# A change to a kernel

A Trainium2 kernel in raw Bass. Each change is traced through the code before it is run; then its result is given, and at the end why.

## The inputs

From the reference program:

~~~python
D_MODEL = 1024
BATCH = 1
SEQ = 256
DEPTH = 2
GRID_W = 64
ROPE_THETA = 10000.0
EPS = 1e-6
Q_BLOCK = 128
MLA_HEADS = 8
MLA_Q_LORA = 256
MLA_KV_LORA = 128
MLA_NOPE = 64
MLA_ROPE = 32
MLA_V = 64
MLA_QK = MLA_NOPE + MLA_ROPE
GQA_HEADS = 8
GQA_KV_HEADS = 2
GQA_HEAD_DIM = 64
POOL_WINDOWS = (2, 4, 8, 16)
POOL_GROUPS = 4
POOL_GROUP = 128
POOL_WIDTH = POOL_GROUPS * POOL_GROUP
N_BRANCH = 3
MLA_OUT = MLA_HEADS * MLA_V
GQA_OUT = GQA_HEADS * GQA_HEAD_DIM
D_FF = 2816
CONV_W = 3
IN_SIZES = (MLA_Q_LORA, MLA_KV_LORA, MLA_ROPE,
            GQA_HEADS * GQA_HEAD_DIM, GQA_KV_HEADS * GQA_HEAD_DIM, GQA_KV_HEADS * GQA_HEAD_DIM,
            POOL_WIDTH, N_BRANCH * D_MODEL)
IN_WIDTH = (MLA_Q_LORA + MLA_KV_LORA + MLA_ROPE
            + (GQA_HEADS + 2 * GQA_KV_HEADS) * GQA_HEAD_DIM
            + POOL_WIDTH + N_BRANCH * D_MODEL)
N_MIXERS = 4
HEAD_DIM = 64
N_HEADS = D_MODEL // HEAD_DIM
ROT_DIM = HEAD_DIM // 4
ROPE_THETA_2 = 500000.0
N_HEADS_DIL = 8
def setup_inputs(seed=0):
    out = dict(first_inputs(seed))
    for name, value in second_inputs(seed + 1).items():
        if name != "x":
            out[name + "_2"] = value
    return out
def setup_inputs(seed=0):
    import zlib
    import numpy as np
    out = dict(_drawn_inputs(seed))
    spreads = {}
    factors = {'mla_q_norm_g': 5.753,
     'mla_kv_norm_g': 3.21,
     'mla_q_head_g': 5.183,
     'mla_k_head_g': 4.9,
     'gqa_q_head_g': 5.758,
     'gqa_k_head_g': 5.49,
     'ffn_conv_b': 4.636,
     'g_ple_2': 30.18}
    for name, (base, spread) in spreads.items():
        noise = np.random.default_rng([zlib.crc32(name.encode()), seed]).standard_normal(out[name].shape)
        drawn = base * np.exp(spread * noise) if base else spread * noise
        out[name] = __import__('jax').numpy.asarray(drawn.astype(out[name].dtype))
    for name, factor in factors.items():
        out[name] = (out[name] * factor).astype(out[name].dtype)
    return out
~~~

## The kernel

This version passes the check below. Parts that the changes do not touch are left out, as marked.

~~~python
from contextlib import ExitStack
import numpy as np
import concourse.bass as bass
from concourse import mybir
F32 = mybir.dt.float32
F32R = mybir.dt.float32r
I32 = mybir.dt.int32
ALU = mybir.AluOpType
ACT = mybir.ActivationFunctionType
AXIS_X = mybir.AxisListType.X
P = 128
SEQ = 256
TT = SEQ // P
D = 1024
# ... lines 15 to 18 left out
MLA_QK = NOPE + ROPE
GQA_H, GQA_KV, HD = 8, 2, 64
# ... lines 21 to 29 left out
DIL_N = 2 * P + 2 * P
PLE = 256
GRID_W = 64
PANEL = 512
UNIT = 1024
# ... lines 35 to 44 left out
def panels_of(first, last, width=PANEL):
# ... lines 46 to 88 left out
SKEWED = 4
BY_HALVES = ("dil_out", "out")
def weight_units():
    units, loads, at = [], [], 0
    for name, layer, source, rows, panels in weight_plan():
        kts = rows // P
        own = []
        for n, panel in enumerate(panels):
# ... lines 97 to 100 left out
            for k0 in first + list(range(len(first), kts, step)):
                nk = 1 if k0 in first else min(step, kts - k0)
# ... lines 103 to 154 left out
def constants():
# ... lines 156 to 175 left out
    order, parts = dilated_order(), []
# ... lines 177 to 187 left out
KTS = {p[0]: p[3] // P for p in weight_plan()}
# ... lines 189 to 191 left out
STAGE_MIX, STAGE_FFN = (0, 2), (1, 3)
STAGE_SB, STAGE_DIL = 4, 7
STAGE_FF, STAGE_PLE = (5, 8), (6, 9)
# ... lines 195 to 228 left out
class Plan:
# ... lines 230 to 232 left out
        self.units, self.loads, self.total = weight_units()
# ... lines 234 to 250 left out
    def add(self, *step):
        self.steps.append(step)
    def after(self, units, what):
        self.due.append([units, what])
    def prefetch(self, n, last=None):
# ... lines 256 to 296 left out
        units = self.own_units(name, l)[:SKEWED]
# ... lines 298 to 336 left out
    def post_normed(self, g, name, l, units, into, take, extra, fill=None):
# ... lines 338 to 357 left out
        add = self.add
# ... lines 359 to 402 left out
    def first_pass(self, name, l):
        units = self.own_units(name, l)[-SKEWED:]
# ... lines 405 to 409 left out
    def mixing(self, l):
        g = STAGE_MIX[l]
        add = self.add
# ... lines 413 to 500 left out
        self.whole("out", l, None, SKEWED)
        units = self.first_pass("out", l)
# ... lines 503 to 509 left out
        turns, last = self.turns(g, 0), units[-1] + SKEWED
        self.cap = last - 2
# ... lines 512 to 515 left out
        self.cap = last - 1
# ... lines 517 to 522 left out
        self.cap = last
        self.late_low.add(last)
# ... lines 525 to 534 left out
        add("split_low", last)
        self.cap = last + 1
# ... lines 537 to 552 left out
    def stick_breaking(self):
        add, g, n_pairs = self.add, STAGE_SB, SB_H // 2
# ... lines 555 to 558 left out
        product = self.linear("sb_out", 0, None, SKEWED)
# ... lines 560 to 586 left out
    def second_ffn(self, l):
        add = self.add
# ... lines 589 to 594 left out
        self.whole("ff_out", l, self.y_panel(STAGE_PLE[l]), SKEWED + 1)
# ... lines 596 to 602 left out
            add("take_gate", l, panel)
            if l + 1 == DEPTH:
                add("store", panel)
            elif panel:
                self.half_done(STAGE_DIL, 1)
            else:
                self.after(2, lambda: self.half_done(STAGE_DIL, 0))
        self.post_normed(STAGE_PLE[l], "ff_out", l, self.first_pass("ff_out", l), "ple_gate", take_gate, (("keep", l),),
                         lambda: embed(1))
        if l + 1 < DEPTH:
            self.whole("ple_gate", l, take_gate)
            return
# ... lines 615 to 626 stand in the diff
        self.after(5, lambda: add("dil_scales"))
        def turn_late():
            if late:
                add("dil_turn", *late.pop())
        def take(panel):
            add("take_dt", panel // 2, panel % 2)
            turn_late()
            late.append((panel // 2, panel % 2))
        self.whole("dil_qk", 0, take)
        values = self.linear("dil_values", 0, lambda hp: add("take_dv", hp))
        product = self.own_units("dil_out", 0)
        next(values)
# ... lines 639 to 683 left out
        self.eng, self.own, self.n, self.met = eng, own, 0, {}
    def wait_ge(self, sem, value):
        if self.met.get(sem.name, 0) < value:
            self.met[sem.name] = value
            self.eng.wait_ge(sem, value)
# ... lines 689 to 704 left out
class Kernel:
# ... lines 706 to 708 left out
        self.units, self.loads = self.plan.units, self.plan.loads
        self.sems = {}
        self.memory()
    def sem(self, name):
        if name not in self.sems:
            self.sems[name] = self.ctx.enter_context(self.nc.semaphore(name))
        return self.sems[name]
    def at(self, *step):
        return self.plan.place[step]
    def panel_done(self, q, name, l, panel):
        q.wait_ge(self.sem("w_used"), self.plan.panel_end[name, l, panel])
# ... lines 720 to 724 left out
    def acc(self, name, panel, l=0):
# ... lines 726 to 728 left out
    def memory(self):
        sb = self.sb
        small = (("consts", N_HELD), ("stat", 320), ("minus_half", 32), ("cols", DEPTH * (N_FIRST_COLS + N_SECOND_COLS)),
                 ("rstd_row", SEQ), ("angles", 64), ("dil_tables", 4 * TT * DIL_ROT // 2))
        self.consts, self.stat, self.half, self.cols, self.r_row, self.angles, self.dil_tables = (
# ... lines 734 to 737 left out
        self.x = by_token(sb("residual", TT * D))
        self.junk = [sb(f"squares{i}", PANEL) for i in range(TT)]
        self.diag = self.junk[0][:, 0:TT * P]
        self.rows = sb("rows", D)
        self.raw = [sb(f"w_raw{i}", UNIT) for i in range(RAW_SLOTS)]
        self.wh = [sb(f"w_high{i}", UNIT, F32R) for i in range(SPLIT_SLOTS)]
        self.wl = [sb(f"w_low{i}", UNIT, F32R) for i in range(SPLIT_SLOTS)]
        first = by_part(sb("x_parts", 2 * DK * SEQ, F32R))
        self.scr = sb("scratch", 4 * UNIT)
        psum = self.ctx.enter_context(self.nc.psum_tensor("psum", [P, 8 * PANEL], F32))[:, :]
        self.bank = [psum[:, i * PANEL:(i + 1) * PANEL] for i in range(8)]
        self.slot = [psum[:, 2 * i * PANEL:2 * (i + 1) * PANEL] for i in range(4)]
        self.xn = self.y = by_token(self.scr[:, 0:TT * D])
        self.arriving = by_tile(self.scr[:, 0:DK * SEQ])
        self.mix, self.ffn, self.up_sums = [], [], []
        for l in range(DEPTH):
            self.mix.append(self.mixing_memory(l))
            with ExitStack() as ctx:
                self.ffn.append([by_tile(sb(f"ffn_{i}_{l}", FT * SEQ, F32R, ctx)) for i in ("high", "low")])
# ... lines 757 to 763 left out
        for l in range(DEPTH):
            with ExitStack() as ctx:
                a = [by_tile(sb(f"ff_{i}_{l}", D_FF_2 // P * SEQ, F32R, ctx)) for i in ("high", "low")]
                emb = by_tile(sb(f"ple_turned_{l}", PLE // P * SEQ, F32, ctx))
                e = [by_tile(sb(f"ple_{i}_{l}", 2 * SEQ, F32R, ctx)) for i in ("high", "low")]
                self.ff.append((a, emb, e, by_token(sb(f"ple_up_{l}", TT * D, F32, ctx))))
    def mixing_memory(self, l):
        m = {}
        with ExitStack() as ctx:
            sb = lambda name, floats, dt=F32: self.sb(f"{name}_{l}", floats, dt, ctx)
            m["gates"] = sb("gates", 3 * TT * D)
# ... lines 775 to 785 left out
            m["mixed"] = [by_tile(sb(f"mixed_{i}", DK * SEQ, F32R)) for i in ("high", "low")]
# ... lines 787 to 801 left out
    def stick_memory(self):
        with ExitStack() as ctx:
            sb = lambda name, floats, dt=F32: self.sb(name, floats, dt, ctx)
            self.sb_q, self.sb_k = by_tile(sb("sb_q", DK * SEQ)), by_tile(sb("sb_k", DK * SEQ))
            self.sb_v = by_token(sb("sb_v", TT * D))
            self.sb_out = [by_tile(sb(f"sb_out_{i}", DK * SEQ, F32R)) for i in ("high", "low")]
# ... lines 808 to 810 left out
            self.sb_fails = [[part(sb(f"sb_fail_{what}{i}", 2 * NZ, F32R)) for what in ("high", "low")] for i in range(2)]
# ... lines 812 to 814 left out
    def dilated_memory(self):
        with ExitStack() as ctx:
# ... lines 817 to 822 left out
            self.dil_out = [by_tile(sb(f"dil_out_{i}", 4 * SEQ, F32R)) for i in ("high", "low")]
# ... lines 824 to 835 left out
        at = DEPTH * N_FIRST_COLS + l * N_SECOND_COLS
# ... lines 837 to 846 left out
    def unit_view(self, held, u):
        return held[u["n"] % SPLIT_SLOTS][:, 0:u["w"] * u["nk"]]
# ... lines 849 to 857 left out
    def sync(self, eng):
        q = Queue(eng, None)
        dram, sem = self.dram, self.sem
# ... lines 861 to 866 left out
        for step in self.plan.steps:
# ... lines 868 to 900 left out
            elif kind == "load_positions":
                q.wait_ge(sem("w_used"), self.plan.panel_end["ffn_down", 1, 1])
# ... lines 903 to 908 left out
            elif kind == "load_ff":
                l, = key
                q.wait_ge(sem("y_added"), self.at("y_add", STAGE_FF[l], 1, 1))
                q.wait_ge(sem("w_used"), self.plan.panel_end["dil_out" if l else "sb_out", 0, 1])
# ... lines 913 to 915 left out
                              ).then_inc(sem("small_loaded"), 16)
            elif kind == "load_dil":
                q.wait_ge(sem("w_used"), self.plan.panel_end["ple_gate", 0, 1])
                q.wait_ge(sem("x_gated"), self.at("take_gate", 0, 1))
                eng.dma_start(self.rows, dram["second_rows"][1, 0].partition_broadcast(P)
                              ).then_inc(sem("gains_loaded"), 16)
                at = CONSTS["dil_add"][0]
                n = TT * (DIL_N + SEQ)
                eng.dma_start(self.dil_mask, dram["consts"][:, at:at + n]).then_inc(sem("masks_loaded"), 16)
            elif kind == "store":
                panel, = key
                q.wait_ge(sem("x_gated"), self.at("take_gate", DEPTH - 1, panel))
# ... lines 928 to 937 stand in the diff
        return to_order(out), got if len(got.shape) > 2 else in_order(got)
    def units_of(self, load):
        return max(u["n"] for u in self.units if u["load"] == load) + 1
    def operands(self, u):
        name, l = u["name"], u["layer"]
        if name in ("proj", "gates_early", "gates"):
            return self.features[STAGE_MIX[l]]
        if name == "up_q":
            return self.mix[l]["gqa_out"]
        if name == "up_kv":
            return [a[:, 2:3, :] for a in self.mix[l]["gqa_out"]]
        if name == "branch_gqa":
# ... lines 950 to 977 left out
    def operand_ready(self, q, u, k, t):
        name, l, sem, at = u["name"], u["layer"], self.sem, self.at
        if name in ("proj", "gates_early", "gates") and l == 0:
            q.wait_ge(sem("arrived_low"), k + 1)
        elif name in ("proj", "gates_early", "gates"):
            q.wait_ge(sem("features_low"), at("turn", STAGE_MIX[l], k // 2))
        elif name in ("up_q", "up_kv"):
            q.wait_ge(sem("lora_low"), at("lora", l, 1 if name == "up_kv" else 0))
        elif name in ("branch_gqa", "branch_mla"):
            q.wait_ge(sem("head_low"), at("head_out", l, (0 if name == "branch_gqa" else GQA_H // 2) + k // 2 * 2))
        elif name == "branch_pool":
            q.wait_ge(sem("pool_low"), at("pool_mix", l, k))
        elif name == "out":
            q.wait_ge(sem("merged_low"), at("merge", l, k // 2))
        elif name == "ffn_up":
            q.wait_ge(sem("tokens_low"), at("low_t", STAGE_FFN[l], t, k // 2))
        elif name == "ffn_down":
            q.wait_ge(sem("ffn_low"), at("ffn_split", l, k // 4))
        elif name in ("sb_in", "sb_values"):
            q.wait_ge(sem("features_low"), at("turn", STAGE_SB, k // 2))
        elif name == "sb_out":
            q.wait_ge(sem("sb_low"), at("sb_low", k))
        elif name in ("dil_qk", "dil_values"):
            q.wait_ge(sem("features_low"), at("turn", STAGE_DIL, k // 2))
        elif name == "dil_out":
            q.wait_ge(sem("dil_low"), at("dil_low", k))
        elif name == "ff_in":
            q.wait_ge(sem("tokens_low"), at("low_t", STAGE_FF[l], t, k // 2))
        elif name == "ff_out":
            q.wait_ge(sem("ff_low"), self.ff_panels(l, self.ff_panel(k)))
        elif name == "ple_up":
            q.wait_ge(sem("emb_low"), at("emb", l))
        elif name == "ple_gate":
            q.wait_ge(sem("tokens_low"), at("low_t", STAGE_PLE[l], t, k // 2))
    def tensor(self, eng):
        q = Queue(eng, None)
        sem, at, bank = self.sem, self.at, self.bank
        ident, ones = self.const("ident"), self.const("ones")
        free = {}
        def acquire(*banks):
            for b in banks:
                if b in free:
                    q.wait_ge(*free[b])
        def turn(out, src):
            return eng.transpose(out, src, ident)
        def turn_pairs(src, blocks, rows, banks, taken):
            for n in range(0, blocks, 2):
                b = banks[(n // 2) % len(banks)]
                acquire(b)
# ... lines 1027 to 1035 left out
        for step in self.plan.steps:
            kind, key = step[0], step[1:]
            if kind == "mm":
                u = self.units[key[0]]
                w, kts = u["w"], KTS[u["name"]]
                s = slot_of(u["name"], u["layer"], u["panel"])
                acc = self.slot[s]
                blocks = key[1:] or tuple(range(TT))
                high, low = self.operands(u)
                wh, wl = (self.unit_view(a, u).rearrange("p (k n) -> p k n", n=w) for a in (self.wh, self.wl))
# ... lines 1046 to 1048 left out
                if u["k0"] == 0 and len(blocks) == TT:
                    acquire(2 * s, 2 * s + 1)
                elif u["k0"] == 0:
                    acquire(2 * s + blocks[0])
                if by_feature and u["name"] in WIDE:
                    parts = self.wide_features(u)
                    for j in range(u["nk"]):
                        k = u["k0"] + j
                        self.operand_ready(q, u, k, blocks[-1])
                        for f in range(w // P):
                            eng.matmul(acc[:, f * PANEL:(f + 1) * PANEL], wh[:, j, f * P:(f + 1) * P],
                                       parts[:, k, :, :].rearrange("p s n -> p (s n)"), start=k == 0, stop=False,
                                       skip_group_check=True)
                    for j in range(u["nk"]):
                        k = u["k0"] + j
                        for f in range(w // P):
# ... lines 1065 to 1070 stand in the diff
                    self.operand_ready(q, u, k, blocks[-1])
                    end = k == kts - 1
                    if by_feature:
                        for f in range(w // P):
                            cut = slice(f * P, (f + 1) * P)
                            o = acc[:, f * SEQ:(f + 1) * SEQ]
                            eng.matmul(o, wh[:, j, cut], high[:, k, :], start=k == 0 and f % 2 == 0, stop=False,
                                       skip_group_check=True)
                            eng.matmul(o, wh[:, j, cut], low[:, k, :], start=False, stop=False, skip_group_check=True)
                            d = eng.matmul(o, wl[:, j, cut], high[:, k, :], start=False, stop=end,
                                           skip_group_check=True)
                    else:
                        for t in blocks:
                            cut = slice(t * P, (t + 1) * P)
                            o = acc[:, t * PANEL:t * PANEL + w]
                            eng.matmul(o, high[:, k, cut], wh[:, j, :], start=k == 0, stop=False,
                                       skip_group_check=True)
                            eng.matmul(o, high[:, k, cut], wl[:, j, :], start=False, stop=False,
                                       skip_group_check=True)
                            d = eng.matmul(o, low[:, k, cut], wh[:, j, :], start=False, stop=end,
                                           skip_group_check=True)
                if blocks[-1]:
                    d.then_inc(sem("w_used"), 1)
# ... lines 1094 to 1103 left out
            elif step in self.turned_panels():
# ... lines 1105 to 1109 left out
                acquire(2 * s, 2 * s + 1)
# ... lines 1111 to 1121 left out
            elif kind == "turn":
# ... lines 1123 to 1125 left out
                acquire(b)
# ... lines 1127 to 1132 left out
            elif kind == "turn_t":
# ... lines 1134 to 1140 left out
                acquire(b)
# ... lines 1142 to 1149 left out
            elif kind == "row":
                q.wait_ge(sem("consts_loaded"), 32)
                acquire(7)
# ... lines 1153 to 1158 left out
            elif kind == "lora":
# ... lines 1160 to 1163 left out
                acquire(b)
# ... lines 1165 to 1181 left out
            elif kind in ("mla_turn_k", "mla_turn_q"):
# ... lines 1183 to 1186 left out
                acquire(b)
# ... lines 1188 to 1193 left out
            elif kind == "scores":
# ... lines 1195 to 1209 left out
                for i in range(2):
                    acquire(4 + i)
# ... lines 1212 to 1216 left out
            elif kind == "p_turn":
                l, n = key
                for i in range(2):
                    prob = self.mix[l]["prob"][n % 2][i]
                    q.wait_ge(sem("p_normed"), 2 * (at("p_norm", l, n) - 1) + i + 1)
                    acquire(6 + i)
# ... lines 1223 to 1228 left out
            elif kind == "av":
# ... lines 1230 to 1232 left out
                for pair in (n, n + 1):
                    c = slice((pair - n) * SEQ, (pair - n + 1) * SEQ)
                    for kt in range(TT):
                        for i in range(2):
# ... lines 1237 to 1241 left out
                            d = eng.matmul(bank[6][HD * i:HD * i + HD, c], val,
                                           m["probt"][pair % 2][i][:, kt * SEQ:(kt + 1) * SEQ],
                                           start=kt == 0, stop=kt == TT - 1, skip_group_check=True)
                d.then_inc(sem("headed"), 1)
                free[6] = (sem("head_low"), at("head_out", l, n))
            elif kind == "pool_mix":
# ... lines 1248 to 1251 left out
                acquire(b)
# ... lines 1253 to 1255 left out
            elif kind == "merge":
# ... lines 1257 to 1259 left out
                acquire(b)
# ... lines 1261 to 1270 left out
            elif kind == "sb_a":
# ... lines 1272 to 1275 left out
                acquire(2 * b, 2 * b + 1)
                q.wait_ge(sem("sb_consts_ready"), 1)
                mask = self.sb_tri[:, 3:4, :].to_broadcast([P, 2, P])
                for i in range(2):
                    own = z[:, i, :].rearrange("p (c n) -> p c n", n=P)[:, 0:3:2, :]
                    eng.matmul(own, self.sb_tri[:, 2, :], mask, start=True, stop=False, skip_group_check=True)
                for i in range(2):
                    rows = slice(HD * i, HD * i + HD)
                    eng.matmul(z[:, i, 0:SEQ], self.sb_k[rows, j, 0:P], self.sb_q[rows, j, :], start=False, stop=True,
                               skip_group_check=True)
                    d = eng.matmul(z[:, i, SEQ:NZ], self.sb_k[rows, j, P:SEQ], self.sb_q[rows, j, P:SEQ], start=False,
                                   stop=True, skip_group_check=True)
                d.then_inc(sem("z_ready"), 1)
            elif kind == "sb_c":
# ... lines 1290 to 1292 left out
                for part, fail in enumerate(self.sb_fails[j % 2]):
                    q.wait_ge(sem(("fail_high_ready", "fail_low_ready")[part]), at("sb_b", j))
                    for i in range(2):
                        eng.matmul(z[:, i, 0:NZ], self.sb_tri[:, 0, :], fail[:, i, :], start=False, stop=True,
                                   skip_group_check=True)
                        d = eng.matmul(z[:, i, P:SEQ], self.sb_tri[:, 1, :], fail[:, i, SEQ:NZ], start=False, stop=True,
                                       skip_group_check=True)
                d.then_inc(sem("later_summed"), 1)
                free[2 * b] = free[2 * b + 1] = (sem("logit_ready"), at(*step))
            elif kind == "sb_d":
# ... lines 1303 to 1307 left out
                for i in range(2):
                    h = 2 * j + i
                    o = bank[b][HD * i:HD * i + HD, :]
                    eng.matmul(o[:, 0:SEQ], self.sb_v[:, 0, HD * h:HD * h + HD], w[:, i, 0:SEQ], start=True, stop=True,
                               skip_group_check=True)
# ... lines 1313 to 1322 left out
            elif kind == "dil_scales":
                order = self.dil_mask[:, TT * DIL_N:].rearrange("p (b n) -> p b n", b=TT)
# ... lines 1325 to 1357 left out
            elif kind == "dil_av":
# ... lines 1359 to 1366 left out
                blocks = [(0, 0), (0, 1), (1, t), (2, t)]
# ... lines 1368 to 1384 left out
        kind, key = step[0], step[1:]
# ... lines 1386 to 1403 left out
    def scalar(self, eng):
        q = Queue(eng, self.sem("act_step"))
        sem, at, bank, act = self.sem, self.at, self.bank, eng.activation
        r = [self.stat[:, 4 + t:5 + t] for t in range(TT)]
        def copy_pair(step, banks, rows, out, n, done, scale=1.0):
            q.wait_ge(sem("pair_turned"), self.plan.pair_end[step] - self.plan.pairs(step) + n + 1)
            b = banks[n % len(banks)]
            act(out[0:rows, 2 * n:2 * n + 2, :], bank[b][0:rows, :].rearrange("p (k s) -> p k s", k=2), ACT.Copy,
                scale=scale).then_inc(sem(done), 1)
        def split_high(out, got, done, scale=1.0):
            act(out, got, ACT.Copy, scale=scale).then_inc(sem(done), 1)
# ... lines 1415 to 1417 left out
        for step in self.plan.steps:
            kind, key = step[0], step[1:]
            if kind == "split":
# ... lines 1421 to 1424 left out
                if u["n"] >= SPLIT_SLOTS:
                    q.wait_ge(sem("w_used"), u["n"] - SPLIT_SLOTS + 1)
                act(self.unit_view(self.wh, u), raw, ACT.Copy).then_inc(sem("w_high"), 1)
            elif kind == "constants":
                q.wait_ge(sem("consts_loaded"), 32)
            elif kind == "arrive":
                k, = key
                q.wait_ge(sem(f"x_arrived{k // 2}"), 16)
                act(self.features[STAGE_MIX[0]][0][:, k, :], self.arriving[:, k, :], ACT.Copy,
                    scale=self.gain(STAGE_MIX[0])[:, k:k + 1]).then_inc(sem("arrived_high"), 1)
            elif kind == "turn":
# ... lines 1436 to 1438 left out
                for i in range(2):
                    k = 2 * j + i
                    out, got = self.tokens_of(g, self.features[g][0][:, k, :], bank[b][:, i * SEQ:(i + 1) * SEQ])
                    d = act(out, got, ACT.Copy, scale=gain[:, k:k + 1])
                d.then_inc(sem("features_high"), 1)
            elif kind == "turn_t":
# ... lines 1445 to 1448 left out
                for i in range(2):
                    k = 2 * part + i
                    d = act(self.features[g][0][:, k, t * P:(t + 1) * P], bank[b][:, i * P:(i + 1) * P], ACT.Copy,
                            scale=gain[:, k:k + 1])
                d.then_inc(sem("tokens_high"), 1)
            elif kind == "square_t":
# ... lines 1455 to 1458 left out
                act(self.junk[0], self.x[:, t, half * PANEL:(half + 1) * PANEL], ACT.Square,
                    accum_out=self.stat[:, 2 * half + t:2 * half + t + 1]).then_inc(sem("tokens_squared"), 1)
# ... lines 1461 to 1468 left out
            elif kind == "xn_t":
                g, t = key
                q.wait_ge(sem("tokens_r_ready"), at("rstd_t", g, t))
                act(self.xn[:, t, 0:PANEL], self.x[:, t, 0:PANEL], ACT.Copy, scale=r[t]).then_inc(sem("xn_first"), 1)
# ... lines 1473 to 1475 left out
            elif kind == "take_c":
# ... lines 1477 to 1480 left out
                for t in range(TT):
                    d = act(self.mix[l]["c"][:, t], a[:, t, 0:N_LORA + ROPE], ACT.Copy, scale=r[t])
                d.then_inc(sem("c_taken"), 1)
            elif kind == "take_gq":
                l, = key
                self.panel_done(q, "proj", l, 1)
                a = self.acc("proj", 1).rearrange("p (t h d) -> p t h d", t=TT, d=HD)
                for t in range(TT):
                    d = act(self.mix[l]["gqk"][:, t, 0:GQA_H, :], a[:, t], ACT.Copy, scale=r[t])
                d.then_inc(sem("gq_taken"), 1)
            elif kind == "take_gkv":
# ... lines 1492 to 1494 left out
                a = by_token(self.acc("proj", 2))
                for t in range(TT):
                    act(m["gqk"][:, t, GQA_H:, :], a[:, t, 0:n_k].rearrange("p (h d) -> p h d", d=HD), ACT.Copy,
                        scale=r[t])
                for t in range(TT):
                    d = act(m["gv"][:, t], a[:, t, n_k:2 * n_k], ACT.Copy, scale=r[t])
                d.then_inc(sem("gkv_taken"), 1)
            elif kind == "lora":
# ... lines 1503 to 1506 left out
                for i, k in enumerate((2,) if j else (0, 1)):
                    d = act(self.mix[l]["gqa_out"][0][:, k, :], bank[6 + j][:, i * SEQ:(i + 1) * SEQ], ACT.Copy,
                            scale=gain[:, k:k + 1])
# ... lines 1510 to 1522 left out
            elif kind == "mla_turn_q":
                l, p = key
                q.wait_ge(sem("m_q_turned"), at(*step))
                act(self.mix[l]["qk"][0:MLA_QK, 2 * p:2 * p + 2, :],
                    bank[5][0:MLA_QK, :].rearrange("p (k s) -> p k s", k=2), ACT.Copy,
                    scale=self.first_col(l, "q_head_g")[0:MLA_QK, :]).then_inc(sem("m_q_taken"), 1)
            elif kind == "take_mq":
# ... lines 1530 to 1533 left out
                act(flat[:, :, panel * PANEL:panel * PANEL + w], by_token(self.acc("up_q", panel))[:, :, 0:w],
                    ACT.Copy).then_inc(sem("mq_taken"), 1)
            elif kind == "take_mkv":
# ... lines 1537 to 1539 left out
                a = self.acc("up_kv", panel).rearrange("p (t h d) -> p t h d", t=TT, d=NOPE + MLA_V)
# ... lines 1541 to 1543 left out
            elif kind == "p_exp":
# ... lines 1545 to 1547 left out
                for i in range(2):
                    st, prob = self.head_stat(n, i), self.mix[l]["prob"][n % 2][i]
                    q.wait_ge(sem("max_ready"), 2 * (at("scores", l, n) - 1) + i + 1)
                    for t in range(TT):
                        c = slice(t * SEQ, (t + 1) * SEQ)
                        d = act(prob[:, c], bank[4 + i][:, c], ACT.Exp, bias=st[:, 2 + t:3 + t], scale=-1.0,
# ... lines 1554 to 1567 left out
            elif kind == "gate_sigmoid":
                l, b, i = key
                part = self.gate(l, b, i)
                q.wait_ge(sem("gates_taken"), at("take_gates", l, 5))
                act(part, part, ACT.Sigmoid).then_inc(sem("gate_ready"), 1)
# ... lines 1573 to 1581 left out
            elif kind == "conv_join":
# ... lines 1583 to 1586 left out
                act(self.up_sums[l][panel % 2], self.wide_parts(self.acc("ffn_up", panel))[1], ACT.Copy
                    ).then_inc(sem("low_copied"), 1)
            elif kind == "conv":
# ... lines 1590 to 1599 left out
                for f, ft in enumerate(fts):
                    d = act(o[:, f, :], up[:, f, :], ACT.Identity, scale=conv_w[:, 2 * FT + ft:2 * FT + ft + 1],
# ... lines 1602 to 1604 left out
            elif kind == "ffn_mult":
                l, pair = key
                n = min(PANEL, D_FF - pair * PANEL) * TT
                gate = self.conv_part(pair, 0)[:, 0:n]
                q.wait_ge(sem("conv_done"), at("conv", l, up_end(pair)))
                act(gate, gate, ACT.Silu).then_inc(sem("silu_done"), 1)
# ... lines 1611 to 1616 left out
            elif kind == "take_qk":
# ... lines 1618 to 1620 left out
                act(out, self.wide_parts(self.acc("sb_in", panel))[1], ACT.Copy).then_inc(sem("low_copied"), 1)
            elif kind == "take_v":
                panel, = key
                self.panel_done(q, "sb_values", 0, panel)
                a = by_token(self.acc("sb_values", panel))
                for t in range(TT):
                    d = act(self.sb_v[:, t, panel * PANEL:(panel + 1) * PANEL], a[:, t], ACT.Copy, scale=r[t])
# ... lines 1628 to 1634 left out
            elif kind == "sb_a":
# ... lines 1636 to 1643 left out
                q.step(act(soft, soft, ACT.Exp, scale=-1.0))
# ... lines 1645 to 1661 left out
            elif kind == "y_square":
# ... lines 1663 to 1667 left out
                act(self.junk[t], by_token(self.acc(name, panel, l))[:, t], ACT.Square,
                    accum_out=self.stat[:, 8 + 2 * panel + t:9 + 2 * panel + t]).then_inc(sem("y_squared"), 1)
            elif kind == "panel_tokens":
                l, = key
                self.panel_done(q, "ffn_up", l, 0)
                act(self.panel_tokens("ffn_up"), self.acc("ffn_up", 0), ACT.Copy).then_inc(sem("panel_taken"), 1)
# ... lines 1674 to 1682 left out
            elif kind == "take_ff":
# ... lines 1684 to 1688 left out
                act(by_tile(sq), self.wide_parts(self.acc("ff_in", panel, l))[1], ACT.Copy).then_inc(sem("low_copied"), 1)
# ... lines 1690 to 1701 left out
            elif kind == "take_up":
                l, panel = key
                self.panel_done(q, "ple_up", l, panel)
                act(self.ff[l][3][:, :, panel * PANEL:(panel + 1) * PANEL], by_token(self.acc("ple_up", panel, l)), ACT.Copy
                    ).then_inc(sem("up_taken"), 1)
            elif kind == "take_gate":
                l, panel = key
                self.panel_done(q, "ple_gate", l, panel)
                q.wait_ge(sem("r_kept"), at("keep", l))
                a = by_token(self.acc("ple_gate", panel, l))
                gate = by_token(self.scr[:, panel * UNIT:(panel + 1) * UNIT])
                q.wait_ge(sem("y_added"), at("y_add", STAGE_PLE[l], 1, 1))
                for t in range(TT):
                    act(gate[:, t, :], a[:, t, :], ACT.Sigmoid, scale=self.stat[:, 14 + t:15 + t]
                        ).then_inc(sem("gate_taken_half"), 1)
            elif kind == "last_gate":
# ... lines 1718 to 1727 stand in the diff
                self.panel_done(q, "dil_values", 0, hp)
                a = by_token(self.acc("dil_values", hp))
                for t in range(TT):
                    d = act(self.dil_v[:, :, t, hp * P:(hp + 1) * P],
                            a[:, t, 0:len(DIL) * P].rearrange("p (g n) -> p g n", g=len(DIL)), ACT.Copy,
                            scale=self.stat[:, 310 + t:311 + t])
                d.then_inc(sem("dv_taken"), 1)
            elif kind == "dil_scales":
                s = self.stat
                q.wait_ge(sem("dil_ordered"), 1)
                q.step(act(s[:, 310:312], bank[7][:, 0:TT], ACT.Copy))
                q.step(act(s[:, 312:314], bank[7][:, 0:TT], ACT.Copy, scale=HD ** -0.5))
                q.settle()
                act(s[:, 314:316], s[:, 312:314], ACT.Copy).then_inc(sem("dil_scaled"), 1)
            elif kind == "take_dt":
# ... lines 1743 to 1748 left out
                a = self.acc("dil_qk", panel).rearrange("p (t h d) -> p t h d", t=TT, d=HD)
                s = 310 if what else 312
                for t in range(TT):
                    d = act(self.dil_tok[what][:, t], a[:, t], ACT.Copy, scale=self.stat[:, s + t:s + t + 1])
# ... lines 1753 to 1756 left out
            elif kind == "dil_exp":
                u, = key
                st = self.stat[:, 128 + 16 * (u % 3):136 + 16 * (u % 3)]
                for i in range(2):
                    prob = self.dil_prob[u % 3][:, i * DIL_N:(i + 1) * DIL_N]
                    q.wait_ge(sem("dil_maxed"), 2 * (at(*step) - 1) + i + 1)
                    act(prob, prob, ACT.Exp, bias=st[:, i:i + 1], scale=-1.0, accum_out=st[:, 2 + i:3 + i]
# ... lines 1764 to 1774 left out
    def head_stat(self, n, i):
        at = 128 + 32 * (n % 2) + 16 * i
        return self.stat[:, at:at + 16]
    def head_stats(self, n):
        at = 128 + 32 * (n % 2)
        return self.stat[:, at:at + 32].rearrange("p (i n) -> p i n", i=2)
    def gate(self, l, b, panel):
        at = (2 * b + panel) * UNIT
        return self.mix[l]["gates"][:, at:at + UNIT]
    def merged(self, l, panel):
        return self.gate(l, 1, panel)
    def last_columns(self, half):
        return slice(half * PANEL // 2, (half + 1) * PANEL // 2)
    def conv_part(self, pair, value):
        at = (pair % 2) * 2 * UNIT + value * UNIT
# ... lines 1790 to 1797 left out
        at = 2 * (panel % 2) * UNIT
# ... lines 1799 to 1809 left out
        pair, value, half = UP_PANELS[panel]
# ... lines 1811 to 1813 left out
        at = value * FT + 4 * pair + 2 * half
# ... lines 1815 to 1817 left out
    def vector(self, eng):
        q = Queue(eng, self.sem("dve_step"))
        sem, at, bank = self.sem, self.at, self.bank
        tt, ts, stt, red = eng.tensor_tensor, eng.tensor_scalar, eng.scalar_tensor_tensor, eng.tensor_reduce
        def copy_pair(step, banks, rows, out, n, done, scale=1.0):
            q.wait_ge(sem("pair_turned"), self.plan.pair_end[step] - self.plan.pairs(step) + n + 1)
            b = banks[n % len(banks)]
            ts(out[0:rows, 2 * n:2 * n + 2, :], bank[b][0:rows, :].rearrange("p (k s) -> p k s", k=2), scale, None,
               ALU.mult).then_inc(sem(done), 1)
        def split_low(out, got, high, done, scale=1.0):
            stt(out, got, scale, high, ALU.mult, ALU.subtract).then_inc(sem(done), 1)
        def head_scale(tile, heads, width, l, summed):
# ... lines 1830 to 1834 left out
            red(self.stat[:, 16:16 + n].rearrange("p (t h) -> p t h", t=TT), sq, AXIS_X, ALU.add
                ).then_inc(sem(summed), 1)
        def rotate(tile, heads, rot, tables, outs, done):
# ... lines 1838 to 1847 left out
            for n, out in enumerate(outs):
                q.step(tt(out[:, :, :, 0:h], tmp[0], tmp[1], ALU.subtract))
                last = tt(out[:, :, :, h:rot], tmp[2], tmp[3], ALU.add)
                if n + 1 < len(outs):
                    q.step(last)
            last.then_inc(sem(done), 1)
        q.step(eng.memset(self.junk[1], 0.0))
        q.wait_ge(sem("first_loaded"), 16)
        for step in self.plan.steps:
            kind, key = step[0], step[1:]
            if kind == "split_low" or kind == "split" and key[0] not in self.plan.late_low:
                u = self.units[key[0]]
                size = u["w"] * u["nk"]
                raw = self.raw[u["load"] % RAW_SLOTS][:, u["from"]:u["from"] + size]
                q.wait_ge(sem("w_high"), u["n"] + 1)
                tt(self.unit_view(self.wl, u), raw, self.unit_view(self.wh, u), ALU.subtract
# ... lines 1864 to 1866 left out
            elif kind == "arrive":
                k, = key
                high, low = self.features[STAGE_MIX[0]]
                q.wait_ge(sem("arrived_high"), k + 1)
                stt(low[:, k, :], self.arriving[:, k, :], self.gain(STAGE_MIX[0])[:, k:k + 1], high[:, k, :], ALU.mult,
                    ALU.subtract).then_inc(sem("arrived_low"), 1)
            elif kind == "turn":
# ... lines 1874 to 1876 left out
                for i in range(2):
                    k = 2 * j + i
                    low, got = self.tokens_of(g, self.features[g][1][:, k, :], bank[b][:, i * SEQ:(i + 1) * SEQ])
                    high, _ = self.tokens_of(g, self.features[g][0][:, k, :], got)
                    d = stt(low, got, gain[:, k:k + 1], high, ALU.mult, ALU.subtract)
                d.then_inc(sem("features_low"), 1)
            elif kind == "square":
# ... lines 1884 to 1887 left out
                else:
                    q.wait_ge(sem("w_used"), 1)
                c = slice(half * PANEL, (half + 1) * PANEL)
                eng.tensor_tensor_reduce(self.junk[1], self.x[:, 1, c], self.x[:, 1, c], 1.0, 0.0, ALU.mult, ALU.add,
                                         self.stat[:, 2 * half + 1:2 * half + 2]).then_inc(sem("squared_odd"), 1)
            elif kind == "rstd":
                g, = key
                s = self.stat
# ... lines 1896 to 1898 left out
                stt(s[:, 2:4], s[:, 2:4], 1.0 / D, s[:, 0:2], ALU.mult, ALU.add).then_inc(sem("mean_whole"), 1)
            elif kind == "low_t":
                g, t, part = key
                b, gain = token_bank(g, t, part), self.gain(g)
                high, low = self.features[g]
                c = slice(t * P, (t + 1) * P)
                q.wait_ge(sem("tokens_high"), at("turn_t", g, t, part))
                for i in range(2):
                    k = 2 * part + i
                    d = stt(low[:, k, c], bank[b][:, i * P:(i + 1) * P], gain[:, k:k + 1], high[:, k, c], ALU.mult,
                            ALU.subtract)
                d.then_inc(sem("tokens_low"), 1)
            elif kind == "residual_t":
# ... lines 1912 to 1915 left out
                a = by_token(self.acc("out", panel))
                tt(self.x[:, t, c], self.x[:, t, c], a[:, t], ALU.add).then_inc(sem("tokens_added"), 1)
            elif kind == "rstd_t":
                g, t = key
                s = self.stat
                q.wait_ge(sem("tokens_squared"), at("square_t", g, t, 1))
                q.wait_ge(sem("tokens_mean_ready"), at("mean_t", g, t))
                stt(s[:, 2 + t:3 + t], s[:, 2 + t:3 + t], 1.0 / D, s[:, t:t + 1], ALU.mult, ALU.add
                    ).then_inc(sem("tokens_mean_whole"), 1)
            elif kind == "xn_t":
                g, t = key
                q.wait_ge(sem("tokens_r_ready"), at("rstd_t", g, t))
                ts(self.xn[:, t, PANEL:D], self.x[:, t, PANEL:D], self.stat[:, 4 + t:5 + t], None, ALU.mult
                   ).then_inc(sem("xn_second"), 1)
            elif kind == "diag":
                g = key[0]
                q.wait_ge(sem("r_ready"), at("rstd", g))
                for t in range(TT):
                    d = ts(self.diag[:, t * P:(t + 1) * P], self.const("ident"), self.stat[:, 4 + t:5 + t], None,
# ... lines 1935 to 1948 left out
            elif kind == "c_norm_a":
                l, = key
                c = self.mix[l]["c"]
                sq, st = by_token(self.scr[:, 0:TT * N_LORA]), self.stat[:, 300:304]
# ... lines 1953 to 1958 left out
            elif kind == "c_norm_b":
                l, = key
                c, rr = self.mix[l]["c"], self.stat[:, 304:308]
# ... lines 1962 to 1966 left out
            elif kind == "lora":
# ... lines 1968 to 1970 left out
                high, low = self.mix[l]["gqa_out"]
# ... lines 1972 to 2039 left out
            elif kind == "take_gates":
# ... lines 2041 to 2045 left out
                gate, acc = by_token(self.gate(l, b, i)), by_token(self.acc(name, p))
# ... lines 2047 to 2068 left out
            elif kind == "head_out":
                l, n = key
                high, low = self.mix[l]["gqa_out" if n < GQA_H // 2 else "mla_out"]
# ... lines 2072 to 2074 left out
            elif kind == "pool_mix":
                l, n = key
                high, low = self.features[STAGE_MIX[l]]
# ... lines 2078 to 2080 left out
            elif kind == "gated":
                l, b, panel = key
                name, _ = self.taken_panel(step)
                gate, total = (by_token(a) for a in (self.gate(l, b, panel), self.merged(l, panel)))
                acc = by_token(self.acc(name, panel))
# ... lines 2086 to 2097 left out
            elif kind == "merge":
                l, i = key
                high, low = self.mix[l]["mixed"]
                ks = slice(2 * i, 2 * i + 2)
                q.wait_ge(sem("merged_high"), at(*step))
                tt(low[:, ks, :], by_tile(bank[4 + i]), high[:, ks, :], ALU.subtract).then_inc(sem("merged_low"), 1)
# ... lines 2104 to 2112 left out
            elif kind == "conv_join":
# ... lines 2114 to 2116 left out
                tt(up, self.wide_parts(self.acc("ffn_up", panel))[0], up, ALU.add).then_inc(sem("joined"), 1)
# ... lines 2118 to 2139 left out
            elif kind == "ffn_mult":
                l, pair = key
                n = min(PANEL, D_FF - pair * PANEL) * TT
                gate, val = self.conv_part(pair, 0)[:, 0:n], self.conv_part(pair, 1)[:, 0:n]
                q.wait_ge(sem("silu_done"), at(*step))
                q.wait_ge(sem("conv_done"), at("conv", l, up_end(pair)))
                tt(gate, gate, val, ALU.mult).then_inc(sem("ffn_multiplied"), 1)
            elif kind == "ffn_split":
# ... lines 2148 to 2150 left out
                high, low = self.ffn[l]
# ... lines 2152 to 2165 left out
            elif kind == "sb_b":
# ... lines 2167 to 2169 left out
                high, low = self.sb_fails[j % 2]
# ... lines 2171 to 2177 left out
                tt(low, fail, high, ALU.subtract).then_inc(sem("fail_low_ready"), 1)
# ... lines 2179 to 2196 left out
            elif kind == "y_gain":
# ... lines 2198 to 2200 left out
                order = [STAGE_FF[0], STAGE_PLE[0], STAGE_FF[1], STAGE_PLE[1]]
                q.wait_ge(sem("gains_loaded"), 16 * (order.index(g) + 1))
# ... lines 2203 to 2211 left out
            elif kind == "ff_tokens":
                l, = key
                a, acc = by_token(self.ff_parts(0)[0]), by_token(self.acc("ff_in", 0, l))
# ... lines 2215 to 2222 left out
            elif kind == "take_ff" and key[1] == 0:
                l, panel = key
                high, low = self.ff[l][0]
# ... lines 2226 to 2238 left out
            elif kind == "ff_square":
# ... lines 2240 to 2242 left out
                high, low = self.ff[l][0]
                tt(low[:, ks, :], by_tile(sq), high[:, ks, :], ALU.subtract).then_inc(sem("ff_low"), 1)
            elif kind == "emb":
                l, = key
                high, low = self.ff[l][2]
                q.wait_ge(sem("emb_high"), at(*step))
                tt(low, self.ff[l][1], high, ALU.subtract).then_inc(sem("emb_low"), 1)
            elif kind == "take_gate":
                l, panel = key
                c = slice(panel * PANEL, (panel + 1) * PANEL)
                gate = by_token(self.scr[:, panel * UNIT:(panel + 1) * UNIT])
# ... lines 2254 to 2260 left out
            elif kind == "last_gate":
                t, half = key
                l, c = DEPTH - 1, self.last_columns(half)
                gate, x = by_token(self.scr[:, UNIT:2 * UNIT])[:, t, c], self.x[:, t, PANEL:D][:, c]
                q.wait_ge(sem("up_taken"), at("take_up", l, 1))
                q.wait_ge(sem("last_sigmoid"), at(*step))
                q.step(tt(gate, gate, self.ff[l][3][:, t, PANEL:D][:, c], ALU.mult))
                q.settle()
                tt(x, x, gate, ALU.add).then_inc(sem("last_gated"), 1)
# ... lines 2270 to 2306 left out
            elif kind == "dil_low":
                j, = key
                q.wait_ge(sem("dil_high"), at("dil_split", j))
                high, low = (in_order(a[:, j, :]) for a in self.dil_out)
                split_low(low, to_order(bank[7][:, 0:SEQ]), high, "dil_low")
    def wide_parts(self, acc):
        acc = by_part(acc)
# ... lines 2314 to 2316 left out
        before = {"ffn_up": l * up, "sb_in": DEPTH * up + 1, "ff_in": DEPTH * up + 8 + 14 * l}
# ... lines 2318 to 2358 left out
    def gpsimd(self, eng):
        q = Queue(eng, self.sem("pool_step"))
        sem, at = self.sem, self.at
# ... lines 2362 to 2369 left out
        for step in self.plan.steps:
            kind, key = step[0], step[1:]
            if kind == "mean":
# ... lines 2373 to 2375 left out
                ts(s[:, 0:2], s[:, 0:2], 1.0 / D, EPS, ALU.mult, ALU.add).then_inc(sem("mean_ready"), 1)
            elif kind == "mean_t":
                g, t = key
                q.wait_ge(sem("tokens_squared"), at("square_t", g, t, 0))
                ts(s[:, t:t + 1], s[:, t:t + 1], 1.0 / D, EPS, ALU.mult, ALU.add).then_inc(sem("tokens_mean_ready"), 1)
# ... lines 2381 to 2387 left out
            elif kind == "y_mean":
                g, t = key
                q.wait_ge(sem("y_squared"), at("y_square", g, t, 0))
                ts(s[:, 8 + t:9 + t], s[:, 8 + t:9 + t], 1.0 / D, EPS, ALU.mult, ALU.add).then_inc(sem("y_mean_ready"), 1)
# ... lines 2392 to 2401 left out
            elif kind == "pads":
                l, = key
                pp = self.mix[l]["pp"]
                if l:
                    q.wait_ge(sem("w_used"), self.plan.panel_end["ffn_down", l - 1, 1])
# ... lines 2407 to 2426 left out
    def window_sums(self, q, eng, l):
# ... lines 2428 to 2432 left out
        for n in range(1, POOL_G):
            d = 2 ** (n - 1)
            lo, hi = 2 * d, pw - 2 * d + 1
            last = tmp[(n - 1) % 2]
# ... lines 2437 to 2474 left out
    units, loads, total = weight_units()
# ... lines 2476 to 2479 left out
    for n, (at, size) in enumerate(loads):
# ... lines 2481 to 2509 left out
def kernel(**inputs):
# ... lines 2511 to 2519 left out
    got = run_bass_kernel_spmd(nc, [{"in_" + n: a for n, a in arrays.items()}], core_ids=[0]).results[0]["out"]
    return np.asarray(got).reshape(1, SEQ, D)
~~~

## The check

Each version is built for the chip and then run in the instruction-level simulator with its race detector on. The run must end, and the outputs must be finite and agree with the reference within bounds. A version can fail by a data race, a semaphore race, a deadlock, NaN or inf, wrong values, a read of memory that it has not written, or a refusal by the build. The simulator fills memory that was never written with NaN and refuses most reads of bytes that still belong to an earlier tile. The race detector takes semaphore waits and drains, with what follows from them, as order. Queue order serves between TensorE's matmuls and transposes, except in the row-tile case below; on another engine it does not order a compute instruction's write after an earlier compute instruction's read, whatever the distance. It also counts as data races, when nothing orders them, two engines on one PSUM bank and 32-partition quadrant, reads included; two matmuls from different row tiles of one tiling mode into one bank and quadrant; and two Pool instructions in which different Q7 cores both read or both write the same 16 partitions, the cores being counted from each operand's start partition. A wait on an engine's compute instruction covers its earlier compute instructions. Most reads of SBUF or PSUM bytes last written under another tensor's name are refused, padding included.

## Change 1, to the kernel above

~~~diff
--- before.py
+++ after.py
@@ -615,12 +615,14 @@
         units = self.first_pass("ple_gate", l)
         add("last_gate", 0, 0)
         add("last_gate", 0, 1)
-        add("last_store", 0)
+        add("last_store", 0, 0)
+        add("last_store", 0, 1)
         self.second_pass(units, {})
         self.panel_end["ple_gate", l, 1] = self.n_used
         add("last_gate", 1, 0)
+        add("last_store", 1, 0)
         add("last_gate", 1, 1)
-        add("last_store", 1)
+        add("last_store", 1, 1)
     def dilated(self):
         add, late = self.add, []
         add("load_dil")
@@ -928,10 +930,11 @@
                 c = slice(panel * PANEL, (panel + 1) * PANEL)
                 eng.dma_start(out[:, :, c], self.x[:, :, c]).then_inc(sem("out_stored"), 16)
             elif kind == "last_store":
-                t, = key
-                q.wait_ge(sem("last_gated"), self.at("last_gate", t, 1))
-                eng.dma_start(out[:, t, PANEL:D], self.x[:, t, PANEL:D]).then_inc(sem("out_stored"), 16)
-        q.wait_ge(sem("out_stored"), 48)
+                t, half = key
+                c = self.last_columns(half)
+                q.wait_ge(sem("last_gated"), self.at("last_gate", t, half))
+                eng.dma_start(out[:, t, PANEL:D][:, c], self.x[:, t, PANEL:D][:, c]).then_inc(sem("out_stored"), 16)
+        q.wait_ge(sem("out_stored"), 80)
     def tokens_of(self, g, out, got):
         if g != STAGE_DIL:
             return out, got
@@ -1065,6 +1068,28 @@
                             d = eng.matmul(acc[:, f * PANEL:f * PANEL + SEQ], wl[:, j, f * P:(f + 1) * P],
                                            high[:, k, :], start=False, stop=k == kts - 1, skip_group_check=True)
                     d.then_inc(sem("w_used"), 1)
+                    continue
+                last = u["n"] - len(self.units) + SKEWED
+                if last >= 0 and blocks == (1,):
+                    if last == 0:
+                        acquire(7)
+                    tiles = range(u["nk"])
+                    order = ([(half, (j,)) for j in tiles for half in range(2)] if last < SKEWED - 1 else
+                             [(half, tiles) for half in range(2)])
+                    for half, js in order:
+                        c = self.last_columns(half)
+                        o = bank[7][:, c] if half else acc[:, PANEL:2 * PANEL][:, c]
+                        for j in js:
+                            k = u["k0"] + j
+                            self.operand_ready(q, u, k, 1)
+                            eng.matmul(o, high[:, k, P:SEQ], wh[:, j, c], start=k == 0, stop=False, skip_group_check=True)
+                            eng.matmul(o, high[:, k, P:SEQ], wl[:, j, c], start=False, stop=False, skip_group_check=True)
+                            d = eng.matmul(o, low[:, k, P:SEQ], wh[:, j, c], start=False, stop=k == kts - 1,
+                                           skip_group_check=True)
+                        if last == SKEWED - 1:
+                            d.then_inc(sem("w_used"), 1)
+                    if last < SKEWED - 1:
+                        d.then_inc(sem("w_used"), 1)
                     continue
                 for j in range(u["nk"]):
                     k = u["k0"] + j
@@ -1718,10 +1743,13 @@
                 t, half = key
                 l, c = DEPTH - 1, self.last_columns(half)
                 self.tokens_done(q, "ple_gate", l, 1, t)
+                if (t, half) == (1, 1):
+                    q.wait_ge(sem("w_used"), len(self.units) + 1)
                 q.wait_ge(sem("r_kept"), at("keep", l))
                 a = by_token(self.acc("ple_gate", 1, l))
                 gate = by_token(self.scr[:, UNIT:2 * UNIT])
-                act(gate[:, t, c], a[:, t, c], ACT.Sigmoid, scale=self.stat[:, 14 + t:15 + t]
+                got = bank[7][:, c] if (t, half) == (1, 1) else a[:, t, c]
+                act(gate[:, t, c], got, ACT.Sigmoid, scale=self.stat[:, 14 + t:15 + t]
                     ).then_inc(sem("last_sigmoid"), 1)
             elif kind == "take_dv":
                 hp, = key
~~~

### Trace

**Step 1. The hunks.**
- Plan tail: `last_store` gains a half index, giving four steps. `("last_store", 1, 0)` sits between the two token-1 gates.
- `sync`: each store waits for its own gate half and moves 256 columns of `self.x` to `out`. The final wait on `out_stored` goes from 48 to 80.
- `tensor`: the last SKEWED units, when `blocks == (1,)`, accumulate columns 0..255 in bank 2s+1 and columns 256..511 in `bank[7]`. The final unit increments `w_used` twice.
- `scalar`: gate (1, 1) waits for `w_used >= len(self.units) + 1` and reads `bank[7]`.

**Step 2. Do the stores add up to 80?** `take_gate` adds `store` when `l + 1 == DEPTH`. The old total of 48 is three DMAs: one `store` and two `last_store`. Now there is one `store` and four `last_store`, so 5 × 16 = 80. The only printed wait on `out_stored` is for the full total, so the Trainium skill's warning about DMAs sharing a semaphore at an intermediate value (its DMA page) does not bite. The count closes.

**Step 3. Does each store follow its data?** Gates are added in the order (0,0), (0,1), (1,0), (1,1), so `at` yields 1, 2, 3, 4. The vector engine ends each with `tt(x, x, gate, ALU.add).then_inc(sem("last_gated"), 1)`, on `self.x[:, t, PANEL:D][:, c]`. Store (0,0) waits for 1 and reads token 0, columns 512..767. Gate (0,1) may then be writing columns 768..1023, which are disjoint. Store (1,0) waits for 3 and (1,1) for 4. `last_columns` gives 0..255 and 256..511 on both sides, so source and destination have the same shape. No byte is stored before its add, and none is written after its store.

Could a store block the sync queue ahead of a weight load that the second pass needs? `first_pass` has already used these same units for token 0, so their raw weights were loaded before gate (0,0) could run. Store (0,0) depends on the first pass only.

**Step 4. Which matmuls take the new path?** `last = u["n"] - len(self.units) + SKEWED` is 0, 1, 2, 3 for the last four units. `blocks = key[1:] or tuple(range(TT))` equals (1,) only for a second-pass step. `first_pass` takes `own_units(name, l)[-SKEWED:]`, and the tail hunk puts this pass at the end of the plan for `ple_gate`. With D = 1024 there are 8 k tiles. A unit holds 1024 floats, so two tiles of width 512, and four units make panel 1: k0 = 0, 2, 4, 6. Lines 97 to 100 hide the exact `step`, but this fits SKEWED. First-pass steps have blocks (0,) and keep the old path into bank 2s.

**Step 5. Accumulation by hand.**
- Unit 0: the order is (0,(0,)), (1,(0,)), (0,(1,)), (1,(1,)). For j=0, half 0, k=0: high·wh with start into bank 2s+1, then wl, then low·wh. Half 1 does the same with start into bank 7. For j=1, k=1 there is no start.
- Unit 2: k = 4 and 5, no start, no stop.
- Unit 3: half 0 for k = 6, 7 with stop at 7, then half 1 for k = 6, 7 with stop at 7.

Each half receives all eight tiles and three products, as in the old loop. Could half 1's start clear half 0's bits? The PSUM page of the Trainium skill says a first matmul clears the bits of its whole bank over the quadrants it writes. Two separate banks are safe; one shared bank would lose half 0's k = 0 sum.

So the question becomes whether 2s+1 is 7, that is s = 3. `slot_of` is left out. The printed code uses bank 7 for transient work (`acquire(7)` in `row`, `bank[6 + j]` in `lora`, `dil_scales`), but that does not fix s for this panel. This stays the main unseen point.

**Step 6. Is bank 7 free when taken?** `if last == 0: acquire(7)` waits on `free[7]`, the mechanism every other writer of bank 7 relies on. The old lines before the branch acquire `2 * s + blocks[0]`, which is bank 2s+1. Could the wait on `free[7]` never be met? Its consumer would have to be planned behind this step. The printed neighbours, `take_gate` of panel 0 and `take_up`, come ahead: vector gate (0,0) already waits for `up_taken` at `take_up` 1, and it stands before `second_pass`. Token turns must finish before these matmuls, through `operand_ready(q, u, k, 1)` on `tokens_low`. The individual entries of `free[7]` are left out, but nothing printed points to a cycle.

**Step 7. `w_used`.** Previously each unit incremented once. Units with last = 0, 1, 2 still increment once, after the loops and on the last `d`. Unit 3 increments after half 0, reaching len(units), and after half 1, reaching len(units)+1. The Trainium skill's TensorE page says matmuls complete in program order, so the first of these covers all of half 0. Both are attached to the producing matmul.

Does the extra increment shift an earlier wait? It is the last one of all. `panel_end["ple_gate", l, 1] = self.n_used` lies after the second pass. `tokens_done` is left out; with the per-unit count it asks for len(units) at t = 1. Slot reuse waits ask for `u["n"] - SPLIT_SLOTS + 1`, below that.

**Step 8. Scalar against TensorE.** Gate (1,0) reads bank 2s+1, columns 0..255, after len(units). TensorE then writes only bank 7, so there is no same-bank meeting unless s = 3. Gate (1,1) reads bank 7 after len(units)+1, when TensorE has no more work there. The old gates (0,0) and (0,1) read bank 2s while the second pass writes 2s+1 and 7. Columns 256..511 of bank 2s+1 are no longer written, and `got` for (1,1) avoids them. Gate (1,0) uses c = 0..255 only. No unwritten read follows.

**Step 9. Operands and skipped code.** `high[:, k, P:SEQ]` is 128×128 stationary and `wh[:, j, c]` is 128×256 moving, both F32R like the old pair. The output is 256 fp32, inside one bank. All use full 128 rows, so no differing row tiles arise. The waits for the split weights at lines 1046 to 1048 precede the branch. `continue` skips only the old per-tile loop and its `w_used` increment within the printed part; the wide path leaves the same way after its own increment. Lines 1094 to 1103 are left out; nothing printed reuses these banks later.

**Step 10. Forecast.** No fault was found in the printed lines. The riskiest new access is the ACT read of `bank[7][:, c]` for (1,1), closed by `q.wait_ge(sem("w_used"), len(self.units) + 1)`. The write into bank 7 is closed by `acquire(7)`. The remaining doubt is the unseen slot of this panel and the entries of `free[7]`. If the slot were 3, a collision or wrong sums would follow. The version is expected to pass.

Verdict before the run: it passes the check (chance of passing: 83 in 100).

### Result

The version passed the check.

## Why change 1 passed

A near version failed with a data race:

~~~text
PsumBankConflict: PSUM bank conflict (core 0): Activation READ(psum) and the earlier PE WRITE(psum) both use PSUM bank 5, partitions 0-31, and nothing orders them: the earlier instruction is PE instruction #7451 and engine Activation is only synchronized with PE instructions through #7445.
Prior Instruction I-9510 :  PE Matmult out=[dt.float32@psum_set+2816:[[4096, 128], [1, 256]]] in=[dt.float32r@w_high1_set+768:[[1024, 128], [1, 256]], dt.float32r@x_parts_next_set+3968:[[4096, 128], [1, 128]]] start_tensor_calc=False stop_tensor_calc=True tile_size=(128, 128) tile_position=(0, 0)  update:S[w_used]++1
[cut]
~~~

From that version to this one:

~~~diff
--- before.py
+++ after.py
@@ -1070,15 +1070,24 @@
                     d.then_inc(sem("w_used"), 1)
                     continue
-                if u["n"] == len(self.units) - 1 and blocks == (1,):
-                    for half in range(2):
+                last = u["n"] - len(self.units) + SKEWED
+                if last >= 0 and blocks == (1,):
+                    if last == 0:
+                        acquire(7)
+                    tiles = range(u["nk"])
+                    order = ([(half, (j,)) for j in tiles for half in range(2)] if last < SKEWED - 1 else
+                             [(half, tiles) for half in range(2)])
+                    for half, js in order:
                         c = self.last_columns(half)
-                        o = acc[:, PANEL:2 * PANEL][:, c]
-                        for j in range(u["nk"]):
+                        o = bank[7][:, c] if half else acc[:, PANEL:2 * PANEL][:, c]
+                        for j in js:
                             k = u["k0"] + j
                             self.operand_ready(q, u, k, 1)
-                            eng.matmul(o, high[:, k, P:SEQ], wh[:, j, c], start=False, stop=False, skip_group_check=True)
+                            eng.matmul(o, high[:, k, P:SEQ], wh[:, j, c], start=k == 0, stop=False, skip_group_check=True)
                             eng.matmul(o, high[:, k, P:SEQ], wl[:, j, c], start=False, stop=False, skip_group_check=True)
                             d = eng.matmul(o, low[:, k, P:SEQ], wh[:, j, c], start=False, stop=k == kts - 1,
                                            skip_group_check=True)
+                        if last == SKEWED - 1:
+                            d.then_inc(sem("w_used"), 1)
+                    if last < SKEWED - 1:
                         d.then_inc(sem("w_used"), 1)
                     continue
@@ -1740,5 +1749,6 @@
                 a = by_token(self.acc("ple_gate", 1, l))
                 gate = by_token(self.scr[:, UNIT:2 * UNIT])
-                act(gate[:, t, c], a[:, t, c], ACT.Sigmoid, scale=self.stat[:, 14 + t:15 + t]
+                got = bank[7][:, c] if (t, half) == (1, 1) else a[:, t, c]
+                act(gate[:, t, c], got, ACT.Sigmoid, scale=self.stat[:, 14 + t:15 + t]
                     ).then_inc(sem("last_sigmoid"), 1)
             elif kind == "take_dv":
~~~

The easiest break was gate (1,0) reading token 1's first half while TensorE still writes the second. Its release is the first of the last unit's two `w_used` increments, and six matmuls of half 1 (two tiles, three products) may still be running.

`o = bank[7][:, c] if half else acc[:, PANEL:2 * PANEL][:, c]` puts those writes in another bank. The last gate follows with `got = bank[7][:, c]`, after the wait for `len(self.units) + 1`.

The near version kept both halves in `acc`. The message shows this: `psum_set+2816` is 5 × 512 + 256, so bank 5, second half. PE #7451 is six instructions past #7445, the last one Activation had synchronized with, and carries the second `w_used` increment. The reader is likely gate (1,0), which the message does not name. Disjoint columns did not help: the deciding rule, in the message and on the PSUM page of the Trainium skill, is bank and quadrant. That page also says such a collision raises an error on the chip.

Separate banks also let each half have `start=k == 0`. `acquire(7)` guards bank 7's earlier use; its `free[7]` entry is left out.

The trace in hindsight. The forecast was right. Step 8 decided it: after the first release "TensorE then writes only bank 7", so gate (1,0) meets no write in its own bank.

One side remark in step 3 is false: "Store (0,0) depends on the first pass only". Its gate also waits for `up_taken` and `r_kept`, as step 6 itself notes for `up_taken`.

Steps 5, 8 and 10 left open whether the slot is 3. The near message gives bank 5, hence slot 2. Its stride 1024 and offset 768 also confirm step 4's two tiles of width 512 per unit. Steps 6 and 7 rested on the left-out `free[7]` entries and `tokens_done`. The pass shows no conflict there in the simulator, and #7445 fits a release after half 0.

To carry over. When a finished part of a PSUM result is released to a reader while matmuls for the rest continue, check that the rest goes to another bank or quadrant; disjoint columns of one bank are not enough.
